# A change to a kernel

A Trainium2 kernel in Tile for eight cores. Each change is traced through the code before it is run; then its result is given, and at the end why.

## The inputs

From the reference program:

~~~python
D_MODEL = 1024
BATCH = 1
SEQ = 1024
DEPTH = 1
GDN_HEADS = 8
GDN_DK = 128
GDN_DV = 128
GDN_CONV = 4
GDN_CHUNK = 64
MLA_HEADS = 8
MLA_Q_RANK = 384
MLA_KV_RANK = 256
MLA_NOPE = 128
MLA_ROPE = 64
MLA_V = 128
ROPE_THETA = 10000.0
Q_BLOCK = 128
D_FF = 2816
FFN_CONV = 3
EPS = 1e-6
SPLIT_SIZES = (
    3 * GDN_HEADS * GDN_DK if GDN_DK == GDN_DV else 2 * GDN_HEADS * GDN_DK + GDN_HEADS * GDN_DV,
    GDN_HEADS * GDN_DV,
    GDN_HEADS,
    GDN_HEADS,
    MLA_Q_RANK,
    MLA_KV_RANK,
    MLA_ROPE,
    D_MODEL,
    D_MODEL,
)
D_IN = sum(SPLIT_SIZES)
kernel_name = "hybrid_gdn_mla_convffn_block"
_drawn_inputs = setup_float32
def setup_float32(seed: int = 0) -> dict:
    key = jax.random.key(0)
    ks = jax.random.split(key, 24)
    L, D = DEPTH, D_MODEL
    nrm = lambda k, shape, fan: jax.random.normal(k, shape, jnp.float32) * (fan ** -0.5)
    gain = lambda k, n: 1.0 + 0.05 * jax.random.normal(k, (L, n), jnp.float32)
    a_log = jnp.log(jax.random.uniform(ks[3], (L, GDN_HEADS), jnp.float32, 1.0, 16.0))
    dt = jnp.exp(jax.random.uniform(ks[4], (L, GDN_HEADS), jnp.float32, math.log(1e-3), math.log(1e-1)))
    dt_bias = dt + jnp.log(-jnp.expm1(-dt))
    return {
        "x": jax.random.normal(ks[0], (BATCH, SEQ, D), jnp.float32),
        "norm_mix_g": gain(ks[1], D),
        "w_in": nrm(ks[2], (L, D, D_IN), D),
        "conv_qkv_w": nrm(ks[5], (L, GDN_CONV, SPLIT_SIZES[0]), GDN_CONV),
        "gdn_a_log": a_log,
        "gdn_dt_bias": dt_bias,
        "gdn_norm_g": gain(ks[6], GDN_DV),
        "mla_q_norm_g": gain(ks[7], MLA_Q_RANK),
        "w_uq": nrm(ks[8], (L, MLA_Q_RANK, MLA_HEADS * (MLA_NOPE + MLA_ROPE)), MLA_Q_RANK),
        "mla_kv_norm_g": gain(ks[9], MLA_KV_RANK),
        "w_ukv": nrm(ks[10], (L, MLA_KV_RANK, MLA_HEADS * (MLA_NOPE + MLA_V)), MLA_KV_RANK),
        "w_o_gdn": nrm(ks[11], (L, GDN_HEADS * GDN_DV, D), GDN_HEADS * GDN_DV),
        "w_o_mla": nrm(ks[12], (L, MLA_HEADS * MLA_V, D), MLA_HEADS * MLA_V),
        "w_out": nrm(ks[13], (L, D, D), D),
        "norm_ffn_g": gain(ks[14], D),
        "w_up": nrm(ks[15], (L, D, 2 * D_FF), D),
        "conv_ffn_w": nrm(ks[16], (L, FFN_CONV, 2 * D_FF), FFN_CONV),
        "w_down": nrm(ks[17], (L, D_FF, D), D_FF),
        "norm_final_g": 1.0 + 0.05 * jax.random.normal(ks[18], (D,), jnp.float32),
    }
def setup_float32(seed=0):
    import zlib
    import numpy as np
    out = dict(_drawn_inputs(seed))
    spreads = {}
    factors = {'gdn_norm_g': 14.728, 'mla_q_norm_g': 8.0, 'mla_kv_norm_g': 8.0, 'norm_ffn_g': 5.809}
    for name, (base, spread) in spreads.items():
        noise = np.random.default_rng([zlib.crc32(name.encode()), seed]).standard_normal(out[name].shape)
        drawn = base * np.exp(spread * noise) if base else spread * noise
        out[name] = __import__('jax').numpy.asarray(drawn.astype(out[name].dtype))
    for name, factor in factors.items():
        out[name] = (out[name] * factor).astype(out[name].dtype)
    return out
def setup_inputs():
    return {k: jnp.asarray(v).astype(jnp.bfloat16) for k, v in setup_float32(0).items()}
~~~

## The kernel

This version passes the check below. Parts that the changes do not touch are left out, as marked.

~~~python
from contextlib import ExitStack
import numpy as np
import ml_dtypes
from concourse import mybir
import concourse.bass as bass
BF = mybir.dt.bfloat16
F = mybir.dt.float32
H = mybir.dt.float16
A = mybir.AluOpType
ACT = mybir.ActivationFunctionType
AX = mybir.AxisListType
GROUPS = [list(range(8))]
ALL = ("core_a", "core_b", "hbm")
NEG = -1.0e30
def input_shard_spec():
    return {
        "w_uq": (None, None, ALL),
        "w_ukv": (None, None, ALL),
        "gdn_a_log": (None, ALL),
        "gdn_dt_bias": (None, ALL),
    }
def _tables():
    p = np.arange(128)
    J, I = p[:, None], p[None, :]
    ident = (J == I).astype(np.float32)
# ... lines 26 to 36 left out
    cb = np.concatenate([ident, mask_u, mask_q] + levels + [rope], 1).astype(ml_dtypes.bfloat16)
# ... lines 38 to 40 left out
    tri = (J <= I).astype(np.float32)
    return cb, rows, tri
def kernel(tc, ins, outs):
    nc = tc.nc
    pid = nc.partition_id()
    cb_np, rows_np, tri_np = _tables()
    cb_d = nc.inline_tensor(cb_np, name="cb_tab")
    rows_d = nc.inline_tensor(rows_np, name="rows_tab")
    tri_d = nc.inline_tensor(tri_np, name="tri_tab")
    x = ins["x"][0]
    w_in = ins["w_in"][0]
    SC = float((128 + 64) ** -0.5)
    with tc.sbuf_pool(name="cst", bufs=1) as C, tc.sbuf_pool(name="ring", bufs=6) as WR, \
# ... lines 54 to 57 left out
        E = phase0.enter_context(tc.sbuf_pool(name="early", bufs=1))
        phase = ExitStack()
        PX = phase.enter_context(tc.sbuf_pool(name="phx", bufs=1))
        phase1 = ExitStack()
        P1 = phase1.enter_context(tc.sbuf_pool(name="pha", bufs=1))
        def xs(name, dt=BF):
            return PX.tile([128, 1024], dt, name=name, tag="xs", bufs=9)
        def psa(dt=F):
            return PA.tile([128, 1024], dt, name="psa", tag="psa")
        def psb(dt=F):
            n = 512 if dt == F else 1024
            return PB.tile([128, n], dt, name="psb", tag="psb")
        def bc(ap, n):
            return ap.unsqueeze(2).to_broadcast([ap.shape[0], ap.shape[1], n])
        def bm(ap, n):
            return ap.unsqueeze(1).to_broadcast([ap.shape[0], n, ap.shape[1]])
        def v3(ap, n=128):
            return ap.rearrange("p (a b) -> p a b", b=n)
        def nosync(inst, other):
            tc.add_manual_dep(inst.ins, other.ins.name, mybir.DependencyInfo(
                mybir.DependencyClass.NoSync, mybir.DependencyReason.DATA), reason="issue order")
        def sync_on(inst, other):
            tc.add_manual_dep(inst.ins, other.ins.name, mybir.DependencyInfo(
                mybir.DependencyClass.Sync, mybir.DependencyReason.DATA), reason="after")
        nc.scalar.preload_act_table_set("natural_log_exp_and_others")
        cb = C.tile([128, cb_np.shape[1]], BF, name="cb")
        NR = 8 + 8 + 3 + 2 + 1 + 12
        rowp = C.tile([NR, 128], BF, name="rowp")
        rowf = C.tile([44, 3, 128], BF, name="rowf")
        hd = C.tile([128, 2], BF, name="hd")
        xo = W.tile([128, 1024], BF, name="xo")
        xh = W.tile([2, 1024], BF, name="xh")
        xt = [xs("x%d" % t) for t in range(8)]
        rtab = C.tile([128, 66], F, name="rtab")
        tri = C.tile([128, 128], F, name="tri")
        nc.sync.dma_start(out=xo[:], in_=x[bass.ds(pid * 128, 128), :])
        nc.sync.dma_start(out=xh[:], in_=x[bass.ds(((pid + 7) % 8) * 128 + 126, 2), :])
        nc.scalar.dma_start(out=cb[:, 0:128], in_=cb_d[:, 0:128])
        for a0, a1, nm, eng in ((0, 8, "norm_mix_g", nc.scalar), (8, 16, "norm_ffn_g", nc.gpsimd), (16, 19, "mla_q_norm_g", nc.gpsimd),
                                (19, 21, "mla_kv_norm_g", nc.gpsimd), (21, 22, "gdn_norm_g", nc.gpsimd)):
            eng.dma_start(out=rowp[a0:a1, :], in_=ins[nm][0].rearrange("(k p) -> k p", p=128))
        for c in range(3):
            nc.scalar.dma_start(out=rowp[22 + 4 * c:26 + 4 * c, :],
                                in_=ins["conv_qkv_w"][0][:, bass.ds(pid * 128 + c * 1024, 128)])
        for t in range(8):
            nc.sync.dma_start(out=xt[t][:], in_=x[t * 128:(t + 1) * 128, :])
        wct = PX.tile([128, 8, 768], BF, name="wct", tag="wcs", bufs=1)
        wc = wct[:, :, 0:720]
        wc_dma = nc.sync.dma_start(out=wc, in_=w_in[:, 4096:4816].rearrange("(k p) c -> p k c", p=128))
        nc.sync.dma_start(out=hd[:, 0:1], in_=ins["gdn_a_log"][:, :].to_broadcast([128, 1]))
        nc.sync.dma_start(out=hd[:, 1:2], in_=ins["gdn_dt_bias"][:, :].to_broadcast([128, 1]))
        nc.sync.dma_start(out=tri[:], in_=tri_d[:, :])
        nc.sync.dma_start(out=rtab[:], in_=rows_d[bass.ds(pid * 128, 128), :])
        wq = P1.tile([128, 4, 8, 128], BF, name="wq")
        for c in (1, 0, 2, 3):
            nc.sync.dma_start(out=wq[:, c], in_=w_in[:, bass.ds(pid * 128 + c * 1024, 128)].rearrange("(k p) c -> p k c", p=128))
        nc.sync.dma_start(out=cb[:, 128:], in_=cb_d[:, 128:])
        wuq = W.tile([128, 3, 192], BF, name="wuq")
        nc.sync.dma_start(out=wuq[:], in_=ins["w_uq"][0].rearrange("(k p) c -> p k c", p=128))
        wukv = W.tile([128, 2, 256], BF, name="wukv")
        nc.sync.dma_start(out=wukv[:], in_=ins["w_ukv"][0].rearrange("(k p) c -> p k c", p=128))
        nc.sync.dma_start(out=rowf[:], in_=ins["conv_ffn_w"][0].rearrange("j (t p) -> t j p", p=128))
        ringdma = {}
        def ring(name):
            return WR.tile([128, 4, 1024], BF, name=name, tag="ring")
        def ring2(name, src):
            hs = []
            for i in range(2):
                t_ = ring(name + str(i))
                ringdma[name + str(i)] = nc.sync.dma_start(out=t_[:], in_=src[i * 512:(i + 1) * 512, :].rearrange("(k p) c -> p k c", p=128))
                hs.append(t_)
            return lambda k, c0, c1: hs[k // 4][:, k % 4, c0:c1]
        w_br = [None, None]
        w_br[0] = ring2("wbr0", w_in[:, 4816:4816 + 1024])
        w_oa = ring2("w_o_gdn", ins["w_o_gdn"][0])
        w_ob = ring2("w_o_mla", ins["w_o_mla"][0])
        w_ou = ring2("w_out", ins["w_out"][0])
        ident = cb[:, 0:128]
        identh = C.tile([128, 128], H, name="identh")
        nc.vector.tensor_copy(identh[:], ident)
        mask_u = cb[:, 128:256]
        mask_q = cb[:, 256:384]
        lev = [cb[:, 384 + l * 128:512 + l * 128] for l in range(7)]
        rope = cb[:, 384 + 896:384 + 896 + 1024]
        onesb = C.tile([128, 128], BF, name="onesb")
        nc.gpsimd.memset(onesb[:], 1.0)
        onesn = C.tile([128, 128], BF, name="onesn")
        nc.gpsimd.memset(onesn[:], 1.0 / 128)
        onesf = C.tile([128, 128], F, name="onesf")
        nc.gpsimd.memset(onesf[:], 1.0)
        cst = C.tile([128, 4], F, name="cst")
# ... lines 149 to 152 left out
        def newton(out, in_, scale, eps):
            sh = list(in_.shape)
            v = SM.tile(sh, F, name="nv", tag="nv%d" % sh[-1])
            y = SM.tile(sh, F, name="ny", tag="ny%d" % sh[-1])
            t = SM.tile(sh, F, name="nt", tag="nt%d" % sh[-1])
            nc.vector.tensor_scalar(v[:], in_, scale, eps, A.mult, A.add)
            nc.vector.tensor_scalar(y[:].bitcast(mybir.dt.int32), v[:].bitcast(mybir.dt.int32), -0.5, 1597463007.0, A.mult, A.add)
            for i in range(2):
                nc.vector.scalar_tensor_tensor(t[:], y[:], -0.5, y[:], A.mult, A.mult)
                nc.vector.tensor_tensor(t[:], t[:], v[:], A.mult)
                nc.vector.scalar_tensor_tensor(out if i == 1 else y[:], t[:], 1.5, y[:], A.add, A.mult)
        pcol_ps = psb(BF)
        nc.tensor.transpose(pcol_ps[:, 0:NR], rowp[:], ident[0:NR, 0:NR])
        pcol = C.tile([128, NR], F, name="pcol")
        nc.vector.tensor_copy(pcol[:], pcol_ps[:, 0:NR])
        g_mix, g_ffn, g_q, g_kv = pcol[:, 0:8], pcol[:, 8:16], pcol[:, 16:19], pcol[:, 19:21]
        g_gdn = pcol[:, 21:22]
        ssx = C.tile([128, 4], F, name="ssx")
        nc.gpsimd.memset(ssx[:], 1.0)
        rx2 = C.tile([128, 2], F, name="rx2")
        rx1 = C.tile([128, 1], F, name="rx1")
        rx = C.tile([128, 8, 1], F, name="rx")
        junk = xs("junk")
        nc.scalar.activation(junk[:, 0:512], xo[:, 0:512], ACT.Square, accum_out=ssx[:, 0:1])
        nc.vector.scalar_tensor_tensor(junk[:, 512:1024], xo[:, 512:1024], 1.0, xo[:, 512:1024], A.mult, A.mult, accum_out=ssx[:, 1:2])
        nc.vector.tensor_tensor(ssx[:, 0:1], ssx[:, 0:1], ssx[:, 1:2], A.add)
        newton(rx1[:], ssx[:, 0:1], 1.0 / 1024, 1e-6)
        with tc.collective(replica_groups=GROUPS, shared_outs=[rx[:]], sems=1) as cc:
            inc = cc.remote_dma_broadcast_einops(rx[:], rx1[:], remote_sem=cc.sems[0], repeat="R p f -> S p R f")
            cc.wait_inc(cc.sems[0], inc, acquire=[rx[:]])
        junk = xs("junk")
        nc.scalar.activation(junk[0:2, :], xh[:], ACT.Square, accum_out=ssx[0:2, 2:3])
        newton(rx2[0:2, 0:1], ssx[0:2, 2:3], 1.0 / 1024, 1e-6)
        dgx = P1.tile([128, 9, 128], H, name="dgx")
        dgh = P1.tile([2, 2], H, name="dgh")
        nc.vector.tensor_scalar(dgx[:, 8], ident, rx1[:, 0:1], None, A.mult)
        nc.vector.tensor_scalar(dgh[:], ident[0:2, 0:2], rx2[0:2, 0:1], None, A.mult)
        hT = P1.tile([128, 8, 1026], H, name="hT")
        nc.gpsimd.memset(hT[:, :, 0:2], 0.0)
        hTo = W.tile([128, 8, 130], H, name="hTo")
        for m0 in (0, 3, 6):
            nm_ = min(3, 8 - m0)
            ps = psb()
            for m in range(nm_):
                k = m0 + m
                nc.tensor.matmul(ps[:, m * 130:m * 130 + 2], xh[:, k * 128:(k + 1) * 128], dgh[:], start=True, stop=True)
                nc.tensor.matmul(ps[:, m * 130 + 2:(m + 1) * 130], xo[:, k * 128:(k + 1) * 128], dgx[:, 8], start=True, stop=True)
            nc.vector.tensor_tensor(hTo[:, m0:m0 + nm_], v3(ps[:, 0:nm_ * 130], 130), bc(g_mix[:, m0:m0 + nm_], 130), A.mult)
        diag = P1.tile([128, 12, 128], BF, name="diag")
        for c in range(3):
            for j in range(4):
                nc.gpsimd.tensor_scalar(diag[:, 4 * c + j], ident, pcol[:, 22 + 4 * c + j:23 + 4 * c + j], None, A.mult)
        for t in range(8):
            dgi = nc.vector.tensor_scalar(dgx[:, t], ident, rx[:, t], None, A.mult)
            if t == 0:
                sync_on(wc_dma, dgi)
        for g in range(2):
            for k in range(8):
                ps = psb()
                for q in range(4):
                    nc.tensor.matmul(ps[:, q * 128:(q + 1) * 128], xt[4 * g + q][:, k * 128:(k + 1) * 128], dgx[:, 4 * g + q], start=True, stop=True)
                dst = hT[:, k, 2 + g * 512:2 + (g + 1) * 512]
                if k % 2 == 0:
                    nc.scalar.activation(dst, ps[:, 0:512], ACT.Copy, scale=g_mix[:, k:k + 1])
                else:
                    nc.vector.tensor_scalar(dst, ps[:, 0:512], g_mix[:, k:k + 1], None, A.mult)
        pab = psb()
        for n in range(8):
            for k in range(8):
                nc.tensor.matmul(pab[:, n * 16:(n + 1) * 16], hT[:, k, 2 + n * 128:130 + n * 128], wc[:, k, 0:16], start=k == 0, stop=k == 7)
        ab = C.tile([128, 8, 16], F, name="ab")
        nc.vector.tensor_copy(ab[:], v3(pab[:, 0:128], 16))
        abh = C.tile([128, 2, 8], F, name="abh")
        nc.vector.tensor_copy(abh[:, 0].unsqueeze(2), ab[:, :, bass.ds(pid, 1)])
        nc.vector.tensor_copy(abh[:, 1].unsqueeze(2), ab[:, :, bass.ds(pid + 8, 1)])
        pq = psb()
        pkv = psb()
        for k in range(8):
            nc.tensor.matmul(pq[:, 0:384], hTo[:, k, 2:130], wc[:, k, 16:400], start=k == 0, stop=k == 7)
        for k in range(8):
            nc.tensor.matmul(pkv[:, 0:320], hTo[:, k, 2:130], wc[:, k, 400:720], start=k == 0, stop=k == 7)
        ssc = C.tile([128, 2], F, name="ssc")
        rc = C.tile([128, 2], F, name="rc")
        jc = xs("junk")
        nc.scalar.activation(jc[:, 0:384], pq[:, 0:384], ACT.Square, scale=float(384.0 ** -0.5), accum_out=ssc[:, 0:1])
        nc.scalar.activation(jc[:, 384:640], pkv[:, 0:256], ACT.Square, scale=1.0 / 16, accum_out=ssc[:, 1:2])
        newton(rc[:], ssc[:], 1.0, 1e-6)
# ... lines 240 to 242 left out
        kp = C.tile([128, 4, 32], F, name="kp")
# ... lines 244 to 255 left out
        cmy = W.tile([128, 768], H, name="cmy")
        nc.vector.tensor_tensor(v3(cmy[:, 0:640]), v3(pt[:, 0:640]), bc(pcol[:, 16:21], 128), A.mult)
        nc.vector.tensor_copy(cmy[:, 640:768], pt[:, 640:768])
        cT = W.tile([128, 8, 768], H, name="cT")
# ... lines 260 to 262 left out
        probe = C.tile([128, 1], H, name="probe")
# ... lines 264 to 267 left out
        hdf = C.tile([128, 2], F, name="hdf")
        nosync(nc.vector.tensor_copy(hdf[:], hd[:]), dgi)
        ea = C.tile([128, 1], F, name="ea")
        ea_i = nc.scalar.activation(ea[:], hdf[:, 0:1], ACT.Exp)
        xa = C.tile([128, 4, 8], F, name="xa")
# ... lines 273 to 275 left out
        nc.scalar.activation(xa[:, 2], xa[:, 1], ACT.Exp, scale=-1.0)
        lnops.append(nc.scalar.activation(xa[:, 2], xa[:, 2], ACT.Ln, bias=1.0))
        nc.vector.tensor_scalar(xa[:, 3], xa[:, 0], 0.0, None, A.max)
        nc.vector.tensor_tensor(xa[:, 3], xa[:, 3], xa[:, 2], A.add)
        glog = C.tile([128, 8], F, name="glog")
        nc.vector.tensor_scalar(glog[:], xa[:, 3], ea[:], -1.0, A.mult, A.mult)
        trig = E.tile([128, 8, 128], F, name="trig")
        nc.vector.tensor_tensor(trig[:], bm(tri[:], 8), bc(glog[:], 128), A.mult)
        pgc = psb()
        nc.tensor.matmul(pgc[:, 0:8], tri[:], glog[:], start=True, stop=True)
        gcol = C.tile([128, 8], F, name="gcol")
        nc.vector.tensor_copy(gcol[:], pgc[:, 0:8])
        ngc = C.tile([128, 8], F, name="ngc")
        nc.vector.tensor_scalar(ngc[:], gcol[:], -1.0, None, A.mult)
        pG = psa()
        for g in range(2):
            nc.tensor.matmul(pG[:, g * 512:(g + 1) * 512], onesf[:], trig[:].rearrange("p a b -> p (a b)")[:, g * 512:(g + 1) * 512], start=True, stop=True)
        egr = E.tile([128, 1024], BF, name="egr")
# ... lines 294 to 296 left out
        gl = C.tile([128, 8], F, name="gl")
        nc.vector.tensor_copy(gl[:].unsqueeze(2), v3(pG[:])[:, :, 127:128])
        dT = E.tile([128, 1024], BF, name="dT")
        for n in range(8):
            nc.scalar.activation(dT[:, n * 128:(n + 1) * 128], pG[:, n * 128:(n + 1) * 128], ACT.Exp, bias=ngc[:, n:n + 1])
        egl = C.tile([128, 8], F, name="egl")
        nc.scalar.activation(egl[:], gl[:], ACT.Exp)
        ecol = C.tile([128, 8], F, name="ecol")
        nc.scalar.activation(ecol[:], gcol[:], ACT.Exp)
        dcol = C.tile([128, 8], F, name="dcol")
        nc.vector.tensor_tensor(dcol[:], gl[:], gcol[:], A.subtract)
        nc.scalar.activation(dcol[:], dcol[:], ACT.Exp)
        act3 = {}
        beta = C.tile([128, 8], F, name="beta")
        def project(c, nm):
            zp = P1.tile([128, 1028], BF, name="zp" + nm, tag="zp", bufs=2)
            nc.gpsimd.memset(zp[:, 0:3], 0.0)
            pss2 = None if nm == "k" else psa()
            for g in range(2):
                ps = psb()[:] if nm == "k" else pss2[:, g * 512:(g + 1) * 512]
                for k in range(8):
                    nc.tensor.matmul(ps, wq[:, c, k], hT[:, k, 2 + g * 512:2 + (g + 1) * 512], start=k == 0, stop=k == 7)
                if g == 0:
                    nc.scalar.activation(zp[:, 3 + g * 512:3 + (g + 1) * 512], ps, ACT.Copy)
                else:
                    nc.vector.tensor_copy(zp[:, 3 + g * 512:3 + (g + 1) * 512], ps)
            pc = psa()
            for g in range(2):
                for j in range(4):
                    nc.tensor.matmul(pc[:, g * 512:(g + 1) * 512], diag[:, 4 * c + j], zp[:, g * 512 + j:g * 512 + j + 512], start=j == 0, stop=j == 3)
            th = P1.tile([128, 1024], BF, name="th", tag="th", bufs=2)
            ti = nc.scalar.activation(th[:], pc[:], ACT.Tanh, scale=0.5)
            for l_ in lnops:
                nosync(ti, l_)
            s2 = W.tile([128, 1040], BF, name="act_" + nm, tag="wa", bufs=4)[:, 0:1024]
            nc.vector.scalar_tensor_tensor(s2[:], th[:], 1.0, pc[:], A.add, A.mult)
            act3[nm] = s2
            if nm == "k":
                ti = nc.scalar.activation(beta[:], abh[:, 1], ACT.Tanh, scale=0.5)
                for l_ in lnops:
                    nosync(ti, l_)
                nc.vector.tensor_scalar(beta[:], beta[:], 0.5, 0.5, A.mult, A.add)
# ... lines 339 to 348 left out
        rk = C.tile([128, 8], F, name="rk")
# ... lines 350 to 352 left out
        rkb = C.tile([128, 3, 8], F, name="rkb")
# ... lines 354 to 368 left out
        U = xs("U")
        for g in range(2):
# ... lines 371 to 374 left out
            nc.vector.tensor_tensor(U[:, gs], ps[:], drk[:, gs], A.mult)
        def Uo_(l):
            uo = xs("Uo")
            (nc.vector if l < 2 else nc.gpsimd).tensor_tensor(v3(uo[:]), v3(U[:]), bm(lev[l], 8), A.mult)
            return uo
        Uo = [Uo_(0), Uo_(1)]
        T = [None, None]
        TT = [None, None]
        for g in range(2):
# ... lines 384 to 386 left out
            T[g] = PX.tile([128, 512], BF, name="T", tag="T", bufs=4)
            nc.vector.tensor_tensor(v3(T[g][:]), bm(ident, 4), v3(ps[:]), A.subtract)
            TT[g] = PX.tile([128, 512], BF, name="TT", tag="TT", bufs=4)
            nc.vector.tensor_tensor(v3(TT[g][:]), bm(ident, 4), v3(Uo[0][:, g * 512:(g + 1) * 512]), A.subtract)
        for l in range(1, 7):
            if l < 6:
                Uo.append(Uo_(l + 1))
            for g in range(2):
# ... lines 395 to 399 left out
                X = PX.tile([128, 512], BF, name="X", tag="X", bufs=3)
                nc.scalar.activation(X[:], ps[:], ACT.Copy, scale=-1.0)
                if l < 6:
# ... lines 403 to 407 left out
                    Tn = PX.tile([128, 512], BF, name="T", tag="T", bufs=4)
# ... lines 409 to 414 left out
                TTn = PX.tile([128, 512], BF, name="TT", tag="TT", bufs=4)
# ... lines 416 to 420 left out
        gg = W.tile([128, 1040], H, name="gg", tag="wa", bufs=4)[:, 0:1024]
        hg = C.tile([128, 1], F, name="hg")
        nc.vector.tensor_scalar(hg[:], g_gdn, 0.5, None, A.mult)
        ps = psa()
# ... lines 425 to 427 left out
        for g in range(2):
            gs = slice(g * 512, (g + 1) * 512)
            th = P1.tile([128, 512], H, name="thg", tag="thg", bufs=1)
# ... lines 431 to 434 left out
        phase1.close()
        S2 = phase1.enter_context(tc.sbuf_pool(name="phb", bufs=1, reuse_waits="tile"))
        rht = PX.tile([128, 8, 768], BF, name="rht", tag="wcs", bufs=1)
        vbk, kda, dq = rht[:, :, 0:256], rht[:, :, 256:512], rht[:, :, 512:768]
# ... lines 439 to 446 left out
        hb = C.tile([128, 8], F, name="hb")
# ... lines 448 to 460 left out
        qs = C.tile([128, 8], F, name="qs")
        nc.vector.tensor_copy(qs[:], pqs[:, 0:8])
        uw = S2.tile([128, 8, 256], BF, name="uw")
        PMT = S2.tile([128, 8, 256], BF, name="PMT")
# ... lines 465 to 484 left out
        S = [None]
        for n in range(7):
            ps = psb()
            nc.tensor.matmul(ps[:, 0:128], kda[:, n, 0:128], uw[:, n, 0:128], start=True, stop=n == 0)
            if n > 0:
                nc.tensor.matmul(ps[:, 0:128], PMT[:, n, 0:128], S[n][:], start=False, stop=True)
            sn = S2.tile([128, 128], BF, name="S", tag="S", bufs=8)
            nc.vector.tensor_copy(sn[:], ps[:, 0:128])
            S.append(sn)
        so_a = W.tile([128, 8, 130], H, name="so_a")
        so_b = W.tile([128, 8, 130], H, name="so_b")
        for so in (so_a, so_b):
            nc.gpsimd.memset(so[:, 0, 0:2], 0.0)
        for g in range(2):
            po = psb()
            for n in range(4 * g, 4 * g + 4):
                sl = slice((n % 4) * 128, (n % 4 + 1) * 128)
                if n > 0:
                    nc.tensor.matmul(po[:, sl], PMT[:, n, 128:256], S[n][:], start=True, stop=False)
                nc.tensor.matmul(po[:, sl], kda[:, n, 128:256], uw[:, n, 0:128], start=n == 0, stop=True)
            og = S2.tile([128, 512], BF, name="og", tag="og", bufs=2)
            nc.vector.tensor_tensor(og[:], po[:], gg[:, g * 512:(g + 1) * 512], A.mult)
            osq = S2.tile([128, 512], BF, name="osq", tag="osq", bufs=1)
            so_s = SM.tile([128, 4], F, name="so_s")
            for n in range(4):
                nc.scalar.activation(osq[:, n * 128:(n + 1) * 128], po[:, n * 128:(n + 1) * 128], ACT.Square, accum_out=so_s[:, n:n + 1])
            nc.vector.tensor_tensor(so_s[:], so_s[:], qs[:, 4 * g:4 * g + 4], A.add)
            ro = SM.tile([128, 4], F, name="ro")
            newton(ro[:], so_s[:], 1.0 / 128, 5.12e-10)
            pot = psb(H)
            on_ = S2.tile([128, 512], H, name="on_", tag="on_", bufs=1)
            for n in range(4):
                nc.vector.tensor_scalar(on_[:, n * 128:(n + 1) * 128], og[:, n * 128:(n + 1) * 128], ro[:, n:n + 1], None, A.mult)
                nc.tensor.transpose(pot[:, n * 128:(n + 1) * 128], on_[:, n * 128:(n + 1) * 128], identh)
            nc.vector.tensor_scalar(so_a[:, 4 * g:4 * g + 4, 2:130], v3(pot[:, 0:512]), hg[:], None, A.mult)
        nc.vector.tensor_copy(so_a[:, 1:8, 0:2], so_a[:, 0:7, 128:130])
        cfw = C.tile([128, 3, 44], F, name="cfw")
        for j in range(3):
            pf = psb(BF)
            nc.tensor.transpose(pf[:, 0:44], rowf[:, j], ident[0:44, 0:44])
            nc.vector.tensor_copy(cfw[:, j, 0:22], pf[:, 0:22])
            nc.vector.tensor_scalar(cfw[:, j, 22:44], pf[:, 22:44], 0.5, None, A.mult)
        sig = {}
        def branch(b):
            sg = W.tile([128, 8, 130], H, name="sig%d" % b)
            for m0 in (0, 6):
                ps = psa()
                nm_ = min(6, 8 - m0)
                for m in range(nm_):
                    o_ = (m // 3) * 512 + (m % 3) * 130
                    for k in range(8):
                        nc.tensor.matmul(ps[:, o_:o_ + 130], w_br[b](k, (m0 + m) * 128, (m0 + m + 1) * 128), hTo[:, k], start=k == 0, stop=k == 7)
                for b_ in range((nm_ + 2) // 3):
                    w_ = min(3, nm_ - 3 * b_)
                    ti = nc.scalar.activation(sg[:, m0 + 3 * b_:m0 + 3 * b_ + w_], v3(ps[:, b_ * 512:b_ * 512 + w_ * 130], 130), ACT.Tanh, scale=0.5)
                    for l_ in lnops:
                        nosync(ti, l_)
            nc.gpsimd.tensor_scalar(sg[:], sg[:], 0.5, 0.5, A.mult, A.add)
            sig[b] = sg
        branch(0)
        wsw = E.tile([128, 3, 128], BF, name="wsw")
# ... lines 546 to 548 left out
        qn = E.tile([128, 1024], H, name="qn")
        qp = E.tile([128, 1024], H, name="qp")
        kn = E.tile([128, 1024], H, name="kn")
        for nm, w_, r0, nj in (("kn", lambda j: wukv[:, j, 0:128], 3, 2), ("qn", lambda j: wuq[:, j, 0:128], 0, 3), ("qp", lambda j: wsw[:, j], 0, 3)):
# ... lines 553 to 560 left out
        vv = E.tile([128, 8, 128], BF, name="vv")
        ps = psa()
        for n in range(8):
            for j in range(2):
                nc.tensor.matmul(ps[:, n * 128:(n + 1) * 128], cT[:, n, (3 + j) * 128:(4 + j) * 128], wukv[:, j, 128:256], start=j == 0, stop=j == 1)
        nc.scalar.activation(vv[:], v3(ps[:]), ACT.Copy)
        wlate = []
        for k in range(8):
            t_ = xs("wlate%d" % k)
            nc.sync.dma_start(out=t_[:], in_=w_in[k * 128:(k + 1) * 128, 4816 + 1024:4816 + 2048])
            wlate.append(t_)
        w_br[1] = lambda k, c0, c1: wlate[k][:, c0:c1]
        mx = C.tile([128, 8, 4], F, name="mx")
        pob = None
        for i in range(8):
            nw = (i + 1) * 128
            ps = psa()
            isl = slice(i * 128, (i + 1) * 128)
            for c0 in range(0, nw, 512):
                c1 = min(nw, c0 + 512)
                last = c1 == nw
                nc.tensor.matmul(ps[:, c0:c1], qn[:, isl], kn[:, c0:c1], start=True, stop=False)
                nc.tensor.matmul(v3(ps[:, c0:c1]), qp[:, isl], cT[:, c0 // 128:c1 // 128, 640:768], start=False, stop=not last)
            nc.tensor.matmul(ps[:, isl], ident, mask_q, start=False, stop=True)
            nc.vector.tensor_reduce(mx[:, i, 0:1], ps[:, 0:nw], AX.X, A.max)
            nc.vector.tensor_scalar(mx[:, i, 1:2], mx[:, i, 0:1], -SC, None, A.mult)
            pi = S2.tile([128, 1024], BF, name="pi", tag="pi", bufs=2)
            nc.scalar.activation(pi[:, 0:nw], ps[:, 0:nw], ACT.Exp, scale=SC, bias=mx[:, i, 1:2], accum_out=mx[:, i, 2:3])
            nc.vector.reciprocal(mx[:, i, 3:4], mx[:, i, 2:3])
            dgr = S2.tile([128, 128], H, name="dgr", tag="dgr", bufs=2)
            nc.vector.tensor_scalar(dgr[:], ident, mx[:, i, 3:4], None, A.mult)
            pT = S2.tile([128, 1024], BF, name="pT", tag="pT", bufs=2)
            for c0 in range(0, nw, 512):
                c1 = min(nw, c0 + 512)
                pp = psb()
                for j in range(c0 // 128, c1 // 128):
                    nc.tensor.matmul(pp[:, j * 128 - c0:(j + 1) * 128 - c0], pi[:, j * 128:(j + 1) * 128], dgr[:], start=True, stop=True)
                if c0 == 0:
                    nc.scalar.activation(pT[:, c0:c1], pp[:, 0:c1 - c0], ACT.Copy)
                else:
                    nc.vector.tensor_copy(pT[:, c0:c1], pp[:, 0:c1 - c0])
            if i % 4 == 0:
                pob = psb()
            for j in range(i + 1):
                nc.tensor.matmul(pob[:, (i % 4) * 128:(i % 4 + 1) * 128], vv[:, j], pT[:, j * 128:(j + 1) * 128], start=j == 0, stop=j == i)
            if i % 4 == 3:
                nc.scalar.activation(so_b[:, i - 3:i + 1, 2:130], v3(pob[:]), ACT.Copy)
        nc.vector.tensor_copy(so_b[:, 1:8, 0:2], so_b[:, 0:7, 128:130])
        branch(1)
        rec = []
        waits = []
        for so, nm in ((so_a, "ao_a"), (so_b, "ao_b")):
            ao = W.tile([128, 8, 130], H, name=nm)
# ... lines 614 to 621 left out
        C2 = phase.enter_context(tc.sbuf_pool(name="phc2", bufs=1, reuse_waits="tile"))
        S2 = phase.enter_context(tc.sbuf_pool(name="phc3", bufs=1, reuse_waits="tile"))
        wd = []
        for gi in range(3):
            n = min(8, 22 - gi * 8)
            wd.append((C2 if gi < 2 else S2).tile([128, n, 1024], BF, name="wd%d" % gi))
        gfin = C2.tile([128, 1024], BF, name="gfin")
        mT = W.tile([128, 1040], H, name="mT", tag="wa", bufs=4)[:].rearrange("p (a b) -> p a b", b=130)
        yb = W.tile([128, 1040], H, name="yb", tag="wa", bufs=4)[:].rearrange("p (a b) -> p a b", b=130)
        first_ya = None
        for ph, (wt, ao) in enumerate(((w_oa, rec[0]), (w_ob, rec[1]))):
            for m0 in (0, 3, 6):
# ... lines 634 to 643 left out
                else:
                    tm = SM.tile([128, 3, 130], H, name="tm", bufs=2)
                    nc.vector.tensor_tensor(tm[:, 0:nm_], pv3, sig[1][:, m0:m0 + nm_], A.mult)
                    nc.vector.tensor_tensor(mT[:, m0:m0 + nm_], tm[:, 0:nm_], yb[:, m0:m0 + nm_], A.add)
        x2T = C1.tile([128, 8, 130], BF, name="x2T")
        x2g = C1.tile([128, 8, 130], BF, name="x2g")
        x2s = C1.tile([128, 8, 130], BF, name="x2s")
# ... lines 651 to 668 left out
        r2 = C.tile([128, 130], H, name="r2")
        newton(r2[:], pss[:, 0:130], 1.0 / 1024, 1e-6)
        nc.vector.tensor_tensor(r2[:, 0:2], r2[:, 0:2], rtab[:, 64:66], A.mult)
        h2 = C1.tile([128, 8, 130], H, name="h2")
        nc.vector.tensor_tensor(h2[:], x2g[:], bm(r2[:], 8), A.mult)
        gT = C1.tile([128, 22, 128], H, name="gT")
        pd = psa()
        wup = ins["w_up"][0]
        def load_wd(gi):
            n = min(8, 22 - gi * 8)
            return nc.sync.dma_start(out=wd[gi][:], in_=ins["w_down"][0][gi * 1024:gi * 1024 + n * 128, :].rearrange("(k p) c -> p k c", p=128))
        sync_on(load_wd(0), first_ya)
        for gi in range(11):
            if gi == 4:
                sync_on(load_wd(1), first_ya)
            if gi == 9:
                sync_on(load_wd(2), first_ya)
                nc.sync.dma_start(out=gfin[:], in_=ins["norm_final_g"][:].unsqueeze(0).to_broadcast([128, 1024]))
            f0 = gi * 2
            wu = ring("wu%d" % gi)
            wuv = wu[:].rearrange("p a b -> p (a b)")
            ws = [wuv[:, 2048 * s_:2048 * (s_ + 1)].rearrange("p (k c) -> p k c", k=8) for s_ in range(2)]
            for s_ in range(2):
                wdma = nc.sync.dma_start(out=ws[s_], in_=wup[:, 2816 * s_ + f0 * 128:2816 * s_ + (f0 + 2) * 128].rearrange("(k p) c -> p k c", p=128))
                if gi < 2:
                    sync_on(wdma, first_ya)
            ub = S2.tile([128, 2, 2, 130], H, name="ub", tag="ub", bufs=3)
            t0 = S2.tile([128, 2, 2, 128], H, name="t0", tag="t0", bufs=2)
            t1 = S2.tile([128, 2, 2, 128], H, name="t1", tag="t1", bufs=2)
            t2 = S2.tile([128, 2, 2, 128], H, name="t2", tag="t2", bufs=2)
# ... lines 699 to 712 left out
            th = S2.tile([128, 2, 128], H, name="fth", tag="fth", bufs=2)
            nc.scalar.activation(th[:], t0[:, 0], ACT.Tanh, scale=0.5)
            sl_ = S2.tile([128, 2, 128], H, name="fsl", tag="fsl", bufs=2)
            nc.vector.scalar_tensor_tensor(sl_[:], th[:], 1.0, t0[:, 0], A.add, A.mult)
            nc.vector.tensor_tensor(gT[:, f0:f0 + 2], sl_[:], t0[:, 1], A.mult)
        ssf = C.tile([128, 2], F, name="ssf")
        rf = C.tile([128, 1], F, name="rf")
        jf = C1.tile([128, 1024], BF, name="jf")
        fo0 = S2.tile([128, 512], BF, name="fo0")
        fo1 = S2.tile([128, 514], BF, name="fo1")
        all0 = S2.tile([128, 8, 512], BF, name="all0")
        all1 = S2.tile([128, 8, 514], BF, name="all1")
# ... lines 725 to 746 left out
        rall = C.tile([128, 8, 1], F, name="rall")
# ... lines 748 to 753 left out
~~~

## The check

Each version is built for the chip and then run in the instruction-level simulator with its race detector on. The run must end, and the outputs must be finite and agree with the reference within bounds. A version can fail by a data race, a semaphore race, a deadlock, NaN or inf, wrong values, a read of memory that it has not written, or a refusal by the build. The simulator fills memory that was never written with NaN and refuses most reads of bytes that still belong to an earlier tile. Tile gives a tile its slot at its first write; tiles of one tag take their slots in the order in which the code first writes them, while other ready work may be reordered; a deadlock over slots is found when the kernel is built.

## Change 1, to the kernel above

~~~diff
--- before.py
+++ after.py
@@ -99,24 +99,30 @@
         for c in range(3):
             nc.scalar.dma_start(out=rowp[22 + 4 * c:26 + 4 * c, :],
                                 in_=ins["conv_qkv_w"][0][:, bass.ds(pid * 128 + c * 1024, 128)])
+        late_dmas = []
+        late_dve = []
         for t in range(8):
-            nc.sync.dma_start(out=xt[t][:], in_=x[t * 128:(t + 1) * 128, :])
+            d_ = nc.sync.dma_start(out=xt[t][:], in_=x[t * 128:(t + 1) * 128, :])
+            if t >= 6:
+                late_dmas.append(d_)
         wct = PX.tile([128, 8, 768], BF, name="wct", tag="wcs", bufs=1)
         wc = wct[:, :, 0:720]
-        wc_dma = nc.sync.dma_start(out=wc, in_=w_in[:, 4096:4816].rearrange("(k p) c -> p k c", p=128))
-        nc.sync.dma_start(out=hd[:, 0:1], in_=ins["gdn_a_log"][:, :].to_broadcast([128, 1]))
-        nc.sync.dma_start(out=hd[:, 1:2], in_=ins["gdn_dt_bias"][:, :].to_broadcast([128, 1]))
-        nc.sync.dma_start(out=tri[:], in_=tri_d[:, :])
-        nc.sync.dma_start(out=rtab[:], in_=rows_d[bass.ds(pid * 128, 128), :])
+        def sdma(**kw):
+            late_dmas.append(nc.sync.dma_start(**kw))
+        sdma(out=wc, in_=w_in[:, 4096:4816].rearrange("(k p) c -> p k c", p=128))
+        sdma(out=hd[:, 0:1], in_=ins["gdn_a_log"][:, :].to_broadcast([128, 1]))
+        sdma(out=hd[:, 1:2], in_=ins["gdn_dt_bias"][:, :].to_broadcast([128, 1]))
+        sdma(out=tri[:], in_=tri_d[:, :])
+        sdma(out=rtab[:], in_=rows_d[bass.ds(pid * 128, 128), :])
         wq = P1.tile([128, 4, 8, 128], BF, name="wq")
         for c in (1, 0, 2, 3):
-            nc.sync.dma_start(out=wq[:, c], in_=w_in[:, bass.ds(pid * 128 + c * 1024, 128)].rearrange("(k p) c -> p k c", p=128))
-        nc.sync.dma_start(out=cb[:, 128:], in_=cb_d[:, 128:])
+            sdma(out=wq[:, c], in_=w_in[:, bass.ds(pid * 128 + c * 1024, 128)].rearrange("(k p) c -> p k c", p=128))
+        sdma(out=cb[:, 128:], in_=cb_d[:, 128:])
         wuq = W.tile([128, 3, 192], BF, name="wuq")
-        nc.sync.dma_start(out=wuq[:], in_=ins["w_uq"][0].rearrange("(k p) c -> p k c", p=128))
+        sdma(out=wuq[:], in_=ins["w_uq"][0].rearrange("(k p) c -> p k c", p=128))
         wukv = W.tile([128, 2, 256], BF, name="wukv")
-        nc.sync.dma_start(out=wukv[:], in_=ins["w_ukv"][0].rearrange("(k p) c -> p k c", p=128))
-        nc.sync.dma_start(out=rowf[:], in_=ins["conv_ffn_w"][0].rearrange("j (t p) -> t j p", p=128))
+        sdma(out=wukv[:], in_=ins["w_ukv"][0].rearrange("(k p) c -> p k c", p=128))
+        sdma(out=rowf[:], in_=ins["conv_ffn_w"][0].rearrange("j (t p) -> t j p", p=128))
         ringdma = {}
         def ring(name):
             return WR.tile([128, 4, 1024], BF, name=name, tag="ring")
@@ -134,7 +140,7 @@
         w_ou = ring2("w_out", ins["w_out"][0])
         ident = cb[:, 0:128]
         identh = C.tile([128, 128], H, name="identh")
-        nc.vector.tensor_copy(identh[:], ident)
+        late_dve.append(nc.vector.tensor_copy(identh[:], ident))
         mask_u = cb[:, 128:256]
         mask_q = cb[:, 256:384]
         lev = [cb[:, 384 + l * 128:512 + l * 128] for l in range(7)]
@@ -160,11 +166,12 @@
             for i in range(2):
                 nc.vector.scalar_tensor_tensor(t[:], y[:], -0.5, y[:], A.mult, A.mult)
                 nc.vector.tensor_tensor(t[:], t[:], v[:], A.mult)
-                nc.vector.scalar_tensor_tensor(out if i == 1 else y[:], t[:], 1.5, y[:], A.add, A.mult)
+                last = nc.vector.scalar_tensor_tensor(out if i == 1 else y[:], t[:], 1.5, y[:], A.add, A.mult)
+            return last
         pcol_ps = psb(BF)
         nc.tensor.transpose(pcol_ps[:, 0:NR], rowp[:], ident[0:NR, 0:NR])
         pcol = C.tile([128, NR], F, name="pcol")
-        nc.vector.tensor_copy(pcol[:], pcol_ps[:, 0:NR])
+        late_dve.append(nc.vector.tensor_copy(pcol[:], pcol_ps[:, 0:NR]))
         g_mix, g_ffn, g_q, g_kv = pcol[:, 0:8], pcol[:, 8:16], pcol[:, 16:19], pcol[:, 19:21]
         g_gdn = pcol[:, 21:22]
         ssx = C.tile([128, 4], F, name="ssx")
@@ -176,7 +183,11 @@
         nc.scalar.activation(junk[:, 0:512], xo[:, 0:512], ACT.Square, accum_out=ssx[:, 0:1])
         nc.vector.scalar_tensor_tensor(junk[:, 512:1024], xo[:, 512:1024], 1.0, xo[:, 512:1024], A.mult, A.mult, accum_out=ssx[:, 1:2])
         nc.vector.tensor_tensor(ssx[:, 0:1], ssx[:, 0:1], ssx[:, 1:2], A.add)
-        newton(rx1[:], ssx[:, 0:1], 1.0 / 1024, 1e-6)
+        rx1_i = newton(rx1[:], ssx[:, 0:1], 1.0 / 1024, 1e-6)
+        for d_ in late_dmas:
+            sync_on(d_, rx1_i)
+        for d_ in late_dve:
+            nosync(d_, rx1_i)
         with tc.collective(replica_groups=GROUPS, shared_outs=[rx[:]], sems=1) as cc:
             inc = cc.remote_dma_broadcast_einops(rx[:], rx1[:], remote_sem=cc.sems[0], repeat="R p f -> S p R f")
             cc.wait_inc(cc.sems[0], inc, acquire=[rx[:]])
@@ -204,15 +215,13 @@
                 nc.gpsimd.tensor_scalar(diag[:, 4 * c + j], ident, pcol[:, 22 + 4 * c + j:23 + 4 * c + j], None, A.mult)
         for t in range(8):
             dgi = nc.vector.tensor_scalar(dgx[:, t], ident, rx[:, t], None, A.mult)
-            if t == 0:
-                sync_on(wc_dma, dgi)
         for g in range(2):
             for k in range(8):
                 ps = psb()
                 for q in range(4):
                     nc.tensor.matmul(ps[:, q * 128:(q + 1) * 128], xt[4 * g + q][:, k * 128:(k + 1) * 128], dgx[:, 4 * g + q], start=True, stop=True)
                 dst = hT[:, k, 2 + g * 512:2 + (g + 1) * 512]
-                if k % 2 == 0:
+                if k % 2 == 0 or k == 7:
                     nc.scalar.activation(dst, ps[:, 0:512], ACT.Copy, scale=g_mix[:, k:k + 1])
                 else:
                     nc.vector.tensor_scalar(dst, ps[:, 0:512], g_mix[:, k:k + 1], None, A.mult)
@@ -225,8 +234,8 @@
         abh = C.tile([128, 2, 8], F, name="abh")
         nc.vector.tensor_copy(abh[:, 0].unsqueeze(2), ab[:, :, bass.ds(pid, 1)])
         nc.vector.tensor_copy(abh[:, 1].unsqueeze(2), ab[:, :, bass.ds(pid + 8, 1)])
-        pq = psb()
-        pkv = psb()
+        pqk = psa()
+        pq, pkv = pqk[:, 0:384], pqk[:, 512:832]
         for k in range(8):
             nc.tensor.matmul(pq[:, 0:384], hTo[:, k, 2:130], wc[:, k, 16:400], start=k == 0, stop=k == 7)
         for k in range(8):
@@ -309,7 +318,7 @@
         act3 = {}
         beta = C.tile([128, 8], F, name="beta")
         def project(c, nm):
-            zp = P1.tile([128, 1028], BF, name="zp" + nm, tag="zp", bufs=2)
+            zp = P1.tile([128, 1028], BF, name="zp" + nm, tag="zp", bufs=3)
             nc.gpsimd.memset(zp[:, 0:3], 0.0)
             pss2 = None if nm == "k" else psa()
             for g in range(2):
@@ -324,7 +333,7 @@
             for g in range(2):
                 for j in range(4):
                     nc.tensor.matmul(pc[:, g * 512:(g + 1) * 512], diag[:, 4 * c + j], zp[:, g * 512 + j:g * 512 + j + 512], start=j == 0, stop=j == 3)
-            th = P1.tile([128, 1024], BF, name="th", tag="th", bufs=2)
+            th = P1.tile([128, 1024], BF, name="th", tag="th", bufs=1)
             ti = nc.scalar.activation(th[:], pc[:], ACT.Tanh, scale=0.5)
             for l_ in lnops:
                 nosync(ti, l_)
@@ -495,29 +504,6 @@
         so_b = W.tile([128, 8, 130], H, name="so_b")
         for so in (so_a, so_b):
             nc.gpsimd.memset(so[:, 0, 0:2], 0.0)
-        for g in range(2):
-            po = psb()
-            for n in range(4 * g, 4 * g + 4):
-                sl = slice((n % 4) * 128, (n % 4 + 1) * 128)
-                if n > 0:
-                    nc.tensor.matmul(po[:, sl], PMT[:, n, 128:256], S[n][:], start=True, stop=False)
-                nc.tensor.matmul(po[:, sl], kda[:, n, 128:256], uw[:, n, 0:128], start=n == 0, stop=True)
-            og = S2.tile([128, 512], BF, name="og", tag="og", bufs=2)
-            nc.vector.tensor_tensor(og[:], po[:], gg[:, g * 512:(g + 1) * 512], A.mult)
-            osq = S2.tile([128, 512], BF, name="osq", tag="osq", bufs=1)
-            so_s = SM.tile([128, 4], F, name="so_s")
-            for n in range(4):
-                nc.scalar.activation(osq[:, n * 128:(n + 1) * 128], po[:, n * 128:(n + 1) * 128], ACT.Square, accum_out=so_s[:, n:n + 1])
-            nc.vector.tensor_tensor(so_s[:], so_s[:], qs[:, 4 * g:4 * g + 4], A.add)
-            ro = SM.tile([128, 4], F, name="ro")
-            newton(ro[:], so_s[:], 1.0 / 128, 5.12e-10)
-            pot = psb(H)
-            on_ = S2.tile([128, 512], H, name="on_", tag="on_", bufs=1)
-            for n in range(4):
-                nc.vector.tensor_scalar(on_[:, n * 128:(n + 1) * 128], og[:, n * 128:(n + 1) * 128], ro[:, n:n + 1], None, A.mult)
-                nc.tensor.transpose(pot[:, n * 128:(n + 1) * 128], on_[:, n * 128:(n + 1) * 128], identh)
-            nc.vector.tensor_scalar(so_a[:, 4 * g:4 * g + 4, 2:130], v3(pot[:, 0:512]), hg[:], None, A.mult)
-        nc.vector.tensor_copy(so_a[:, 1:8, 0:2], so_a[:, 0:7, 128:130])
         cfw = C.tile([128, 3, 44], F, name="cfw")
         for j in range(3):
             pf = psb(BF)
@@ -571,10 +557,9 @@
             wlate.append(t_)
         w_br[1] = lambda k, c0, c1: wlate[k][:, c0:c1]
         mx = C.tile([128, 8, 4], F, name="mx")
-        pob = None
-        for i in range(8):
+        for i in (3, 7, 2, 6, 1, 5, 0, 4):
             nw = (i + 1) * 128
-            ps = psa()
+            ps = psa() if i >= 4 else psb()
             isl = slice(i * 128, (i + 1) * 128)
             for c0 in range(0, nw, 512):
                 c1 = min(nw, c0 + 512)
@@ -584,12 +569,12 @@
             nc.tensor.matmul(ps[:, isl], ident, mask_q, start=False, stop=True)
             nc.vector.tensor_reduce(mx[:, i, 0:1], ps[:, 0:nw], AX.X, A.max)
             nc.vector.tensor_scalar(mx[:, i, 1:2], mx[:, i, 0:1], -SC, None, A.mult)
-            pi = S2.tile([128, 1024], BF, name="pi", tag="pi", bufs=2)
+            pi = S2.tile([128, 1024], BF, name="pi", tag="pi", bufs=3)
             nc.scalar.activation(pi[:, 0:nw], ps[:, 0:nw], ACT.Exp, scale=SC, bias=mx[:, i, 1:2], accum_out=mx[:, i, 2:3])
             nc.vector.reciprocal(mx[:, i, 3:4], mx[:, i, 2:3])
-            dgr = S2.tile([128, 128], H, name="dgr", tag="dgr", bufs=2)
+            dgr = S2.tile([128, 128], H, name="dgr", tag="dgr", bufs=3)
             nc.vector.tensor_scalar(dgr[:], ident, mx[:, i, 3:4], None, A.mult)
-            pT = S2.tile([128, 1024], BF, name="pT", tag="pT", bufs=2)
+            pT = S2.tile([128, 1024], BF, name="pT", tag="pT", bufs=3)
             for c0 in range(0, nw, 512):
                 c1 = min(nw, c0 + 512)
                 pp = psb()
@@ -599,13 +584,35 @@
                     nc.scalar.activation(pT[:, c0:c1], pp[:, 0:c1 - c0], ACT.Copy)
                 else:
                     nc.vector.tensor_copy(pT[:, c0:c1], pp[:, 0:c1 - c0])
-            if i % 4 == 0:
-                pob = psb()
+            pob = psb()
             for j in range(i + 1):
-                nc.tensor.matmul(pob[:, (i % 4) * 128:(i % 4 + 1) * 128], vv[:, j], pT[:, j * 128:(j + 1) * 128], start=j == 0, stop=j == i)
-            if i % 4 == 3:
-                nc.scalar.activation(so_b[:, i - 3:i + 1, 2:130], v3(pob[:]), ACT.Copy)
-        nc.vector.tensor_copy(so_b[:, 1:8, 0:2], so_b[:, 0:7, 128:130])
+                nc.tensor.matmul(pob[:, 0:128], vv[:, j], pT[:, j * 128:(j + 1) * 128], start=j == 0, stop=j == i)
+            nc.scalar.activation(so_b[:, i, 2:130], pob[:, 0:128], ACT.Copy)
+        sob_i = nc.vector.tensor_copy(so_b[:, 1:8, 0:2], so_b[:, 0:7, 128:130])
+        so_s = C.tile([128, 8], F, name="so_s")
+        og = S2.tile([128, 1024], BF, name="og")
+        osq = S2.tile([128, 512], BF, name="osq")
+        for g in range(2):
+            po = psb()
+            for n in range(4 * g, 4 * g + 4):
+                sl = slice((n % 4) * 128, (n % 4 + 1) * 128)
+                if n > 0:
+                    nc.tensor.matmul(po[:, sl], PMT[:, n, 128:256], S[n][:], start=True, stop=False)
+                nc.tensor.matmul(po[:, sl], kda[:, n, 128:256], uw[:, n, 0:128], start=n == 0, stop=True)
+            for n in range(4 * g, 4 * g + 4):
+                sl = slice((n % 4) * 128, (n % 4 + 1) * 128)
+                nc.scalar.activation(osq[:, sl], po[:, sl], ACT.Square, accum_out=so_s[:, n:n + 1])
+            nc.vector.tensor_tensor(og[:, g * 512:(g + 1) * 512], po[:], gg[:, g * 512:(g + 1) * 512], A.mult)
+        nc.vector.tensor_tensor(so_s[:], so_s[:], qs[:], A.add)
+        ro = C.tile([128, 8], F, name="ro")
+        newton(ro[:], so_s[:], 1.0 / 128, 5.12e-10)
+        on_ = S2.tile([128, 1024], H, name="on_")
+        pot = psb(H)
+        for n in range(8):
+            nc.vector.tensor_scalar(on_[:, n * 128:(n + 1) * 128], og[:, n * 128:(n + 1) * 128], ro[:, n:n + 1], None, A.mult)
+            nc.tensor.transpose(pot[:, n * 128:(n + 1) * 128], on_[:, n * 128:(n + 1) * 128], identh)
+        nc.vector.tensor_scalar(so_a[:, :, 2:130], v3(pot[:]), hg[:], None, A.mult)
+        nc.vector.tensor_copy(so_a[:, 1:8, 0:2], so_a[:, 0:7, 128:130])
         branch(1)
         rec = []
         waits = []
@@ -677,12 +684,12 @@
         def load_wd(gi):
             n = min(8, 22 - gi * 8)
             return nc.sync.dma_start(out=wd[gi][:], in_=ins["w_down"][0][gi * 1024:gi * 1024 + n * 128, :].rearrange("(k p) c -> p k c", p=128))
-        sync_on(load_wd(0), first_ya)
+        sync_on(load_wd(0), sob_i)
         for gi in range(11):
             if gi == 4:
-                sync_on(load_wd(1), first_ya)
+                sync_on(load_wd(1), sob_i)
             if gi == 9:
-                sync_on(load_wd(2), first_ya)
+                sync_on(load_wd(2), sob_i)
                 nc.sync.dma_start(out=gfin[:], in_=ins["norm_final_g"][:].unsqueeze(0).to_broadcast([128, 1024]))
             f0 = gi * 2
             wu = ring("wu%d" % gi)
@@ -691,7 +698,7 @@
             for s_ in range(2):
                 wdma = nc.sync.dma_start(out=ws[s_], in_=wup[:, 2816 * s_ + f0 * 128:2816 * s_ + (f0 + 2) * 128].rearrange("(k p) c -> p k c", p=128))
                 if gi < 2:
-                    sync_on(wdma, first_ya)
+                    sync_on(wdma, sob_i)
             ub = S2.tile([128, 2, 2, 130], H, name="ub", tag="ub", bufs=3)
             t0 = S2.tile([128, 2, 2, 128], H, name="t0", tag="t0", bufs=2)
             t1 = S2.tile([128, 2, 2, 128], H, name="t1", tag="t1", bufs=2)
~~~

### Trace

1. Hunks in order.
- Load hunk: the DMAs of `xt[6]` and `xt[7]` (tag `xs`, `bufs=9`), and those of `wc`, `hd`, `tri`, `rtab`, `wq`, `cb[:, 128:]`, `wuq`, `wukv`, `rowf`, are collected in `late_dmas`.
- `identh` and `pcol` copies are collected in `late_dve`.
- `newton` returns its last instruction; `rx1_i` is that of `rx1`.
- `sync_on(d_, rx1_i)` for every late DMA, `nosync(d_, rx1_i)` for both copies; the old `sync_on(wc_dma, dgi)` goes.
- `k == 7` evacuations of `hT` move to ScalarE.
- `pq`, `pkv` become two slices of one `psa()` tile.
- `zp` goes from 2 to 3 buffers, `th` from 2 to 1.
- The GDN output block moves behind attention, with `og`, `on_`, `so_s`, `ro` reshaped and one `pot`.
- The attention loop runs 3, 7, 2, 6, 1, 5, 0, 4; `ps` is a `psb` for `i < 4`; `pi`, `dgr`, `pT` get 3 buffers; `pob` is one tile per `i`.
- `load_wd` and the first `w_up` loads wait on `sob_i` instead of `first_ya`.

2. Direction of the new edges. `sync_on(inst, other)` makes `inst` wait for `other`. Here `inst` is a DMA written early in the code and `other` is the last op of `newton(rx1[:], ssx[:, 0:1], ...)`, written later. The removed `sync_on(wc_dma, dgi)` had the same early-waits-for-late form, so the question is whether anything upstream of `rx1_i` needs a late DMA.

3. Data upstream of `rx1_i`. `newton` reads `ssx[:, 0:1]`, which comes from `nc.vector.tensor_tensor(ssx[:, 0:1], ssx[:, 0:1], ssx[:, 1:2], A.add)`. Its inputs are the accumulators of
`nc.scalar.activation(junk[:, 0:512], xo[:, 0:512], ACT.Square, accum_out=ssx[:, 0:1])`
and of the `scalar_tensor_tensor` into `junk[:, 512:1024]`. Both read only `xo`, whose DMA is a plain `nc.sync.dma_start`, not late. `ssx` is preset by a GpSimd memset. By data alone there is no cycle.

4. Slots upstream of `rx1_i`. Both of those instructions also write `junk`, and `junk = xs("junk")` uses `tag="xs", bufs=9`, the tag of `xt = [xs("x%d" % t) for t in range(8)]`. Tag order of first writes in the code:
- x0 to x5: the first six DMAs of the `xt` loop, free to go at once.
- x6: `d_` with `t == 6`, in `late_dmas`.
- x7: `d_` with `t == 7`, in `late_dmas`.
- junk: the ScalarE Square.

There are nine slots for nine tiles, so capacity is enough. The question is whether `junk` may take its slot while x6 and x7 have none.

5. A tile gets its slot at its first write, and tiles of one tag are first written in the order in which the code writes them. The Square into `junk` therefore cannot be placed before the DMA into x7, and that one not before the DMA into x6. Other ready work may be reordered, but not these three. After x0 to x5 have slots 0 to 5, the next tile of the tag is x6.
- x6's DMA waits for `rx1_i` (`sync_on(d_, rx1_i)`).
- `rx1_i` waits for `ssx[:, 0:1]`.
- `ssx[:, 0:1]` waits for the Square, whose output is `junk`.
- `junk` waits for its turn in tag `xs`, behind x6 and x7.

This closes a cycle of four links. The free slots 6, 7 and 8 do not break it, since the order, not the count, blocks `junk`.

6. Could another path escape the cycle? The VectorE half of the square sum writes the same `junk` tile, so it is no earlier holder from outside the tag. No other `xs` tile is created between. The second `junk`, for `xh`, comes later still. In the passing code x6 and x7 carried no added edge: their DMAs were ready at once and `junk` followed, and `wc_dma`, of tag `wcs`, waited on a later op. Tag `wcs` has no user before `rht`, so that edge was harmless. Limiting the late set by `if t >= 6` is exactly what places `xs` tiles in it.

7. The remaining late operations. `wc`, `hd`, `tri`, `rtab`, `wq`, `rowf`, `wuq`, `wukv` and `cb[:, 128:]` are not read by `xo`'s chain. `identh` and `pcol` copies read `cb[:, 0:128]` and `pcol_ps`; the first part of `cb` is loaded on the scalar queue, outside the late set. Nothing in `newton` reads `pcol`. These edges are acyclic.

8. `hT` and the projections. A ScalarE Copy with a `[128, 1]` scale is the form already used for even `k`. `pqk[:, 0:384]` is 1536 bytes in bank 0 of its tile, and `pqk[:, 512:832]` starts at byte 2048, in the other bank. The Trainium skill's PSUM page says a `first_mm` matmul clears bits only in its own 2 KiB bank, so the two accumulation groups stay apart.

9. Attention. For `i = 3`, `nw = 512` and `psb` holds 512 fp32; for `i = 7`, `nw = 1024` in `psa`; for `i = 0`, `nw = 128`, with `last` true at once and the mask matmul as the stop. `pob[:, 0:128]` is written in full before its copy. The eight copies fill `so_b[:, i, 2:130]` for i = 0 to 7 before the halo copy reads blocks 0 to 6. Order does not matter there.

10. GDN block. `S[n]` for n = 1 to 7 exists in 8 slots, so every state survives to the late read. `pot = psb(H)` is 1024 fp16, 2048 bytes, one bank; eight transposes fill 8 × 128 columns, even unit-step runs. `so_s` gets all eight columns over both `g` trips before `qs` is added. `gg` is the fourth `wa` tile, and its last read now comes later but still before `mT` is written.

11. Space. The named `phb` tiles grow by 2048 (`pi`) + 2048 (`pT`) + 256 (`dgr`) + 1024 (`on_`) = 5376 bytes, while `og` stays at 2048 and `osq` at 1024. Its named tiles come to about 28 KiB, against about 38 KiB for the named `pha` tiles whose space it follows. `pha` grows by 2056 − 2048 = 8 bytes. Left-out tiles prevent a whole total; nothing printed points to an overflow.

12. `sob_i` is written before `load_wd`, so its edges point backwards in the code, and nothing upstream of `sob_i` waits for those loads.

13. Weighing. The only fault found is the cycle x6 DMA → `rx1_i` → Square into `junk` → tag order → x6 DMA. It exists on every schedule and is met while slots are given out, before any simulated value. The forecast is a deadlock found when the kernel is built. The remaining doubt is whether the builder relaxes the tag order when spare slots exist, which the stated ordering speaks against.

Verdict before the run: it deadlocks (chance of passing: 6 in 100).

### Result

The version deadlocked.

~~~text
concourse.bass_interp.DeadlockException: Deadlock detected!
Core 0, ins I-162, InstDMACopy from kernel.py::105 deadlocked waiting for instruction I-232, InstTensorScalarPtr from kernel.py::169 to complete in instruction I-162
Core 0, ins I-163, InstDMACopy from kernel.py::105 deadlocked waiting for instruction I-232, InstTensorScalarPtr from kernel.py::169 to complete in instruction I-163
Core 0, ins I-163, InstDMACopy from kernel.py::105 deadlocked waiting for instruction I-162, InstDMACopy from kernel.py::105 to start in instruction I-163
Core 0, ins I-165, InstDMACopy from kernel.py::111 deadlocked waiting for instruction I-232, InstTensorScalarPtr from kernel.py::169 to complete in instruction I-165
Core 0, ins I-166, InstDMACopy from kernel.py::111 deadlocked waiting for instruction I-232, InstTensorScalarPtr from kernel.py::169 to complete in instruction I-166
Core 0, ins I-171, InstDMACopy from kernel.py::111 deadlocked waiti
~~~

## Trying a fix

Step 5 found this cycle. I-162 and I-163, from line 105, are likely the x6 and x7 loads; each waits for I-232, likely `rx1_i`. The message is cut before what I-232 waits for. The first `junk` must leave tag `xs`; the unused `hTo` serves without extra space.

~~~diff
--- before.py
+++ after.py
@@ -180,5 +180,6 @@
         rx1 = C.tile([128, 1], F, name="rx1")
         rx = C.tile([128, 8, 1], F, name="rx")
-        junk = xs("junk")
+        hTo = W.tile([128, 8, 130], H, name="hTo")
+        junk = hTo[:].rearrange("p a b -> p (a b)")
         nc.scalar.activation(junk[:, 0:512], xo[:, 0:512], ACT.Square, accum_out=ssx[:, 0:1])
         nc.vector.scalar_tensor_tensor(junk[:, 512:1024], xo[:, 512:1024], 1.0, xo[:, 512:1024], A.mult, A.mult, accum_out=ssx[:, 1:2])
@@ -201,5 +202,4 @@
         hT = P1.tile([128, 8, 1026], H, name="hT")
         nc.gpsimd.memset(hT[:, :, 0:2], 0.0)
-        hTo = W.tile([128, 8, 130], H, name="hTo")
         for m0 in (0, 3, 6):
             nm_ = min(3, 8 - m0)
~~~

The squares of `xo` no longer need an `xs` slot, so `rx1_i` can finish before the x6 and x7 loads. `hTo` holds 1040 fp16 columns, enough for 1024 squares, and is rewritten in full afterwards. The second `junk` takes the ninth `xs` slot and is not upstream of `rx1_i`. No space is added by the patch. What remains is a fault in the untested later hunks: PSUM slots in left-out lines or the size of pool `phb`. Chance of passing: 81 in 100.

The patched version passed the check.

The run confirms that moving the first `junk` out of tag `xs` ends the deadlock; the patched version was not run on a chip. The patch cures the fault and gives up no part of the change. The new order on `hTo` adds no new dependence: its rewrite already needed `rx1` through `dgx[:, 8]`. The second `junk` still takes an `xs` slot behind x6 and x7; it could move too. No hunk is proven alone.

## Why change 1 failed

The deciding rule is stated with the check: tiles of one tag are first written in the order in which the code writes them. A free slot does not let a later tile pass an earlier one whose first write is waiting.

Before the change, the x6 and x7 loads carried no added edge, so they could take their slots ahead of `junk` without waiting for `newton`. Every added edge is still in the patched version.

On a chip. The build stops while the instructions are being ordered, so no program exists and nothing reaches a chip.

The trace in hindsight. The forecast was right, and step 5 decided it. Step 6 is false in "Tag `wcs` has no user before `rht`": `wct` is that tag's first user, and `wc_dma` fills it. The old edge was harmless because nothing upstream of `dgi` needed `wcs`. Recounted, step 11's 5376 bytes and 8 bytes stand as tile bytes before any padding of the slots. Step 10's "fourth `wa` tile" rests on left-out calls of `project`. Step 13's doubt about spare slots is settled: they did not relax the order. The patched version showed no second fault.

To carry over. When a change makes an early load wait for a later instruction, check not only that instruction's data but every tile that it or anything upstream of it writes: one in the same tag as the load's tile, first written after it in code order, closes a cycle even with a slot free.
